# A change to a kernel

A Trainium2 kernel in Tile. Each change is traced through the code before it is run; then its result is given, and at the end why.

## The inputs

From the reference program:

~~~python
D_MODEL = 2048
BATCH = 1
SEQ = 512
DEPTH = 1
GDN_HEADS = 8
GDN_HEAD_DIM = 128
GDN_CONV = 4
GDN_CHUNK = 64
GDN_QK = GDN_HEADS * GDN_HEAD_DIM
GDN_V = GDN_HEADS * GDN_HEAD_DIM
GDN_CONV_CH = 2 * GDN_QK + GDN_V
MLA_HEADS = 8
QK_NOPE = 128
QK_ROPE = 64
V_HEAD = 128
Q_LORA = 512
KV_LORA = 512
ROPE_THETA = 10000.0
Q_BLOCK = 128
MAX_POS_OFFSET = 1024
MIX_WIDTH = GDN_V + MLA_HEADS * V_HEAD
D_FF = ((8 * D_MODEL + 3 * 256 - 1) // (3 * 256)) * 256
EPS = 1e-6
IN_WIDTH = GDN_CONV_CH + GDN_V + 2 * GDN_HEADS + Q_LORA + KV_LORA + QK_ROPE
IN_SPLITS = (
    GDN_CONV_CH,
    GDN_CONV_CH + GDN_V,
    GDN_CONV_CH + GDN_V + GDN_HEADS,
    GDN_CONV_CH + GDN_V + 2 * GDN_HEADS,
    GDN_CONV_CH + GDN_V + 2 * GDN_HEADS + Q_LORA,
    GDN_CONV_CH + GDN_V + 2 * GDN_HEADS + Q_LORA + KV_LORA,
)
kernel_name = "hymba_gdn_mla_swiglu_layer"
_drawn_inputs = setup_inputs
def setup_inputs(seed: int = 0) -> dict:
    key = jax.random.key(seed)
    ks = jax.random.split(key, 20)
    L = DEPTH
    f32 = jnp.float32
    def nrm(k, shape, fan_in):
        return jax.random.normal(k, shape, f32) * fan_in ** -0.5
    def gain(k, shape):
        return 1.0 + 0.02 * jax.random.normal(k, shape, f32)
    x = jax.random.normal(ks[0], (BATCH, SEQ, D_MODEL), f32)
    offsets = jax.random.randint(ks[1], (BATCH, 1), 0, MAX_POS_OFFSET, dtype=jnp.int32)
    positions = offsets + jnp.arange(SEQ, dtype=jnp.int32)[None, :]
    attn_norm_w = gain(ks[2], (L, D_MODEL))
    w_in = nrm(ks[3], (L, D_MODEL, IN_WIDTH), D_MODEL)
    conv_w = nrm(ks[4], (L, GDN_CONV, GDN_CONV_CH), GDN_CONV)
    a_log = jnp.log(jax.random.uniform(ks[5], (L, GDN_HEADS), f32, 1.0, 16.0))
    dt = jnp.exp(jax.random.uniform(ks[6], (L, GDN_HEADS), f32, math.log(1e-3), math.log(1e-1)))
    dt_bias = dt + jnp.log(-jnp.expm1(-dt))
    gdn_norm_w = gain(ks[7], (L, GDN_HEAD_DIM))
    q_norm_w = gain(ks[8], (L, Q_LORA))
    w_uq = nrm(ks[9], (L, Q_LORA, MLA_HEADS * (QK_NOPE + QK_ROPE)), Q_LORA)
    kv_norm_w = gain(ks[10], (L, KV_LORA))
    w_ukv = nrm(ks[11], (L, KV_LORA, MLA_HEADS * (QK_NOPE + V_HEAD)), KV_LORA)
    mla_out_norm_w = gain(ks[12], (L, V_HEAD))
    w_out = nrm(ks[13], (L, MIX_WIDTH, D_MODEL), MIX_WIDTH)
    ffn_norm_w = gain(ks[14], (L, D_MODEL))
    w_gate = nrm(ks[15], (L, D_MODEL, D_FF), D_MODEL)
    w_up = nrm(ks[16], (L, D_MODEL, D_FF), D_MODEL)
    w_down = nrm(ks[17], (L, D_FF, D_MODEL), D_FF)
    final_norm_w = gain(ks[18], (D_MODEL,))
    return {"x": x, "positions": positions, "attn_norm_w": attn_norm_w, "w_in": w_in,
            "conv_w": conv_w, "a_log": a_log, "dt_bias": dt_bias, "gdn_norm_w": gdn_norm_w,
            "q_norm_w": q_norm_w, "w_uq": w_uq, "kv_norm_w": kv_norm_w, "w_ukv": w_ukv,
            "mla_out_norm_w": mla_out_norm_w, "w_out": w_out, "ffn_norm_w": ffn_norm_w,
            "w_gate": w_gate, "w_up": w_up, "w_down": w_down, "final_norm_w": final_norm_w}
def setup_inputs(seed=0):
    import zlib
    import numpy as np
    out = dict(_drawn_inputs(seed))
    spreads = {}
    factors = {'gdn_norm_w': 7.977,
     'q_norm_w': 5.173,
     'kv_norm_w': 3.342,
     'mla_out_norm_w': 5.109,
     'ffn_norm_w': 4.606,
     'final_norm_w': 2.835}
    for name, (base, spread) in spreads.items():
        noise = np.random.default_rng([zlib.crc32(name.encode()), seed]).standard_normal(out[name].shape)
        drawn = base * np.exp(spread * noise) if base else spread * noise
        out[name] = __import__('jax').numpy.asarray(drawn.astype(out[name].dtype))
    for name, factor in factors.items():
        out[name] = (out[name] * factor).astype(out[name].dtype)
    return out
~~~

## The kernel

This version passes the check below. Parts that the changes do not touch are left out, as marked.

~~~python
import math
from contextlib import ExitStack
import numpy as np
import concourse.bass as bass
import concourse.tile as tile
from concourse import mybir
from concourse._compat import with_exitstack
F32 = mybir.dt.float32
F32R = mybir.dt.float32r
I32 = mybir.dt.int32
AF = mybir.ActivationFunctionType
ALU = mybir.AluOpType
AX = mybir.AxisListType
PSUM = bass.MemoryType.PSUM
P = 128
S = 512
D = 2048
NT = S // P
KD = D // P
NH = 8
DFF = 5632
NFF = DFF // P
EPS = 1e-6
ROPE_THETA = 10000.0
IN_W = 5200
# ... lines 26 to 29 left out
SCALE = 192.0 ** -0.5
ORDER = "0ppp0p1ppp01p1"
LAST = "0ppp0p1ppp01ppp1"
BASE = 16
NB = P // BASE
LEVELS = (16, 32, 64)
NEG = -1.0e30
HALF = P // 2
H = S // 2
C_UP, C_ONE, C_CAUS = (i * P for i in range(3))
C_LV = 3 * P
C_FREQ = C_LV + (len(LEVELS) - 1) * HALF
C_SGN = C_FREQ + 1
C_BLK = C_SGN + 1
C_ROW = C_BLK + NB
C_N = C_ROW + BASE
TWO_PI = 2.0 * math.pi
def _pieces():
    out, rest = [], TWO_PI
    for k in range(3):
        e = math.floor(math.log2(rest))
        q = 2.0 ** (e - 8)
        c = math.floor(rest / q) * q
        out.append(c)
        rest -= c
    out.append(float(np.float32(rest)))
    return out
PI_PARTS = _pieces()
# ... lines 58 to 75 left out
def layer_kernel(ctx: ExitStack, tc: tile.TileContext, x, positions, w_in, a_log, dt_bias, w_uq, w_ukv,
                 w_out, w_gate, w_up, w_down, final_norm_w, first, consts, out):
    nc = tc.nc
    const = ctx.enter_context(tc.tile_pool(name="const", bufs=1))
    wp = ctx.enter_context(tc.tile_pool(name="wp", bufs=3))
    ps = {}
    ps_stack = ctx.enter_context(ExitStack())
    def banks(**tags):
        ps_stack.close()
        ps.clear()
        for tag, n in tags.items():
            ps[tag] = ps_stack.enter_context(tc.tile_pool(name="ps_" + tag, bufs=n, space=PSUM, reuse_waits="tile"))
    def pbank(tag):
        return ps[tag].tile([P, S], F32, name=tag, tag=tag)
    def acc():
        return pbank("acc")
    def bank():
        return pbank("bank")
    banks(acc=4, bank=4)
    raws = {"pool": wp, "bufs": 2}
    def load_w(src, k, n, dst=None):
        raw = raws["pool"].tile([P, 1024], F32, name="raw", tag="raw", bufs=raws["bufs"])
        if dst is None:
            hi = wp.tile([P, 1024], F32R, name="whi", tag="whi")
            lo = wp.tile([P, 1024], F32R, name="wlo", tag="wlo")
        else:
            hi, lo = dst
        v = raw[:, :k * n].rearrange("p (k n) -> p k n", k=k)
        off = 0
        for part in (src if isinstance(src, list) else [src]):
            if len(part.shape) == 4:
                w = part.shape[2] * part.shape[3]
                v4 = v[:, :, off:off + w].rearrange("p k (a n) -> p k a n", a=part.shape[2])
                for j in range(k):
                    nc.sync.dma_start(v4[:, j], part[:, j])
            else:
                w = part.shape[2]
                nc.sync.dma_start(v[:, :, off:off + w], part)
            off += w
        nc.scalar.copy(hi[:, :k * n], raw[:, :k * n])
        nc.vector.tensor_tensor(out=lo[:, :k * n], in0=raw[:, :k * n],
                                in1=hi[:, :k * n].bitcast(F32), op=ALU.subtract)
        return (hi[:, :k * n].rearrange("p (k n) -> p k n", k=k),
                lo[:, :k * n].rearrange("p (k n) -> p k n", k=k))
    def mm3(ps, lh, ll, rh, rl, start, stop, further=False):
        nc.tensor.matmul(ps, lhsT=lh, rhs=rh, start=start, stop=False, skip_group_check=further)
        nc.tensor.matmul(ps, lhsT=lh, rhs=rl, start=False, stop=False, skip_group_check=further)
        nc.tensor.matmul(ps, lhsT=ll, rhs=rh, start=False, stop=stop, skip_group_check=further)
    def mm(ps, l, r, start=True, stop=True):
        nc.tensor.matmul(ps, lhsT=l, rhs=r, start=start, stop=stop)
    cst = const.tile([P, C_N], F32, name="cst")
    fst = const.tile([P, P], F32, name="fst")
    hn = const.tile([P, 4, NH], F32, name="hn")
    vec = const.tile([P, 2, P], F32, name="vec")
    rbc = const.tile([P, S], F32, name="rbc")
    nhalf = const.tile([P, 8], F32, name="nhalf")
# ... lines 132 to 135 left out
    def over_tiles(ap):
        return ap.rearrange("p (o c) -> p o c", o=1).broadcast_to([P, NT, ap.shape[1]])
    def rsq(out_ap, in_ap):
        nc.gpsimd.tensor_tensor(out=out_ap, in0=in_ap, in1=nhalf[:, :in_ap.shape[1]], op=ALU.pow)
# ... lines 140 to 142 left out
    w_out_v = w_out.rearrange("(k p) n -> p k n", p=P)
    wg_v = w_gate.rearrange("(k p) n -> p k n", p=P)
    wu_v = w_up.rearrange("(k p) n -> p k n", p=P)
    wd_v = w_down.rearrange("(k p) n -> p k n", p=P)
# ... lines 147 to 150 left out
    def pool(stack, name, bufs=1, side=None):
        return stack.enter_context(tc.tile_pool(name=name, bufs=bufs, side=side, reuse_waits="tile"))
    pool(right, "edge", side="right").tile([P, 32], F32, name="edge")
    hT_stack = right.enter_context(ExitStack())
    hpool = pool(hT_stack, "hT", side="right")
    hh = hpool.tile([P, KD, S], F32R, name="hh")
    hl = hpool.tile([P, KD, S], F32R, name="hl")
    xv = x.rearrange("(t p) d -> p t d", p=P)
    ssx = const.tile([P, NT, 20], F32, name="ssx")[:, :, 0:D // H]
    st4 = const.tile([P, 8], F32, name="st4")
    rstd = const.tile([P, NT], F32, name="rstd")
# ... lines 162 to 164 left out
    rows = xp.tile([P, 2, P], F32, name="rows", tag="rows", bufs=1)
# ... lines 166 to 170 left out
    xc = [xp.tile([P, NT, S], F32, name="xc", tag="xc") for _ in range(4)]
    for c in range(4):
        for o, n in ((0, 256), (256, 256)) if c == 0 else ((0, S),):
            nc.sync.dma_start(xc[c][:, :, o:o + n], xv[:, :, c * S + o:c * S + o + n])
        if c < 3:
            pre.append(load_w(w_in_v[:, 4 * c:4 * c + 4, 0:256], 4, 256))
    nc.sync.dma_start(cst, consts)
    vp = bank()
    nc.tensor.transpose(vp[:, P:P + 42], rows[0:42, 1, :], ident[0:42, 0:42])
    nc.vector.tensor_copy(vec[:, 1, 0:42], vp[:, P:P + 42])
    for k in range(KD):
# ... lines 182 to 187 left out
        nc.vector.scalar_tensor_tensor(out=hl[:, k, :], in0=tp, scalar=wk,
                                       in1=hh[:, k, :].bitcast(F32), op0=ALU.mult, op1=ALU.subtract)
    vp = bank()
    nc.tensor.transpose(vp[:, 0:96], rows[0:96, 0, :], ident[0:96, 0:96])
    nc.vector.tensor_copy(vec[:, 0, 0:96], vp[:, 0:96])
    for c in range(4):
        for t4 in range(NT):
            jx = xp.tile([P, S], F32, name="jx", tag="jx", bufs=1)
# ... lines 196 to 200 left out
    def rows_of(pl_, col, dst, tag, bufs=1, spare=0):
        dg = pl_.tile([P, S + spare], F32, name="dg", tag=tag, bufs=bufs)
        dg = dg[:, 0:S].rearrange("p (t c) -> p t c", t=NT)
        rp = bank()
        for t4 in range(NT):
            nc.vector.tensor_scalar(out=dg[:, t4, :], in0=ident, scalar1=col[:, t4:t4 + 1], scalar2=None,
                                    op0=ALU.mult)
            mm(rp[:, t4 * P:(t4 + 1) * P], ones, dg[:, t4, :])
        if dst is not None:
            nc.vector.tensor_copy(dst, rp)
        return rp
    rows_of(xp, rstd, rbc, "dg")
    rstd2 = const.tile([P, NT], F32, name="rstd2")
# ... lines 214 to 222 left out
    mixg = pool(mix_stack, "mixg").tile([P, NH, S], F32, name="mixg")
    mla_left = left.enter_context(ExitStack())
    cp = pool(mla_left, "cp")
    cqh = cp.tile([P, NT, S], F32R, name="cqh")
    cql = cp.tile([P, NT, S], F32R, name="cql")
    cosT = cp.tile([P, S], F32, name="cosT")
    sinT = cp.tile([P, S], F32, name="sinT")
    kr = [cp.tile([P, S], F32R, name=f"kr{f}") for f in range(2)]
    gd_stack = left.enter_context(ExitStack())
    gd = pool(gd_stack, "gd", bufs=2)
    dram = gd_stack.enter_context(tc.tile_pool(name="dram", bufs=2, space=bass.MemoryType.DRAM))
    def t4view(ap):
        return ap.rearrange("p (t c) -> p t c", t=NT)
    def split(dst_h, dst_l, src, w=None):
        if w is None:
            nc.scalar.copy(dst_h, src)
            nc.vector.tensor_tensor(out=dst_l, in0=src, in1=dst_h.bitcast(F32), op=ALU.subtract)
        else:
            nc.scalar.mul(dst_h, src, w)
            nc.vector.scalar_tensor_tensor(out=dst_l, in0=src, scalar=w, in1=dst_h.bitcast(F32),
                                           op0=ALU.mult, op1=ALU.subtract)
    def rotate(src, his, los, t1, t2):
        nc.vector.tensor_tensor(out=t1, in0=src, in1=cosT, op=ALU.mult)
        for b in range(4):
            o, i = slice(b * 32, b * 32 + 32), slice((b ^ 1) * 32, (b ^ 1) * 32 + 32)
            nc.vector.tensor_tensor(out=t2[o], in0=src[i], in1=sinT[i], op=ALU.mult)
        nc.gpsimd.tensor_tensor(out=t1, in0=t1, in1=t2, op=ALU.add)
        for f in range(2):
            split(his[f], los[f], t1[64 * f:64 * f + 64])
    def row(name, bufs=2):
        return gd.tile([P, S], F32, name="s_" + name, tag=name, bufs=bufs)
    ba = gd.tile([P, NT, 16], F32, name="ba", tag="ba", bufs=1)
    def narrow():
        a = acc()
        for kk in range(2):
            ks = slice(8 * kk, 8 * kk + 8)
            wh, wl = load_w([w_in_v[:, ks, KR0:KR0 + 64], w_in_v[:, ks, BA0:BA0 + 16]], 8, 80)
            for j in range(8):
                k = 8 * kk + j
                mm3(a[0:80, :], wh[:, j, :], wl[:, j, :], hh[:, k, :], hl[:, k, :], k == 0, k == KD - 1)
        n80 = row("es")
# ... lines 264 to 272 left out
    sc = gd.tile([P, 10, NT, NH], F32, name="sc", tag="sc", bufs=1)
    ea, tt_, ab, e_, z_, pl, beta, g_, gc, dec = (sc[:, i] for i in range(10))
    egc = gd.tile([P, NT, NH], F32, name="egc", tag="egc", bufs=1)
    egl = gd.tile([P, NT, NH], F32, name="egl", tag="egl", bufs=1)
    def perhead(row):
        return hn[:, row:row + 1, :].broadcast_to([P, NT, NH])
    gT = gd.tile([40, S], F32R, name="gT", tag="gT", bufs=1)
    sel = const.tile([40, NH], F32R, name="sel")
    def gates():
# ... lines 282 to 310 left out
        nc.scalar.activation(egl, glp, AF.Exp)
        nc.vector.tensor_tensor(out=dec, in0=glp, in1=gc, op=ALU.subtract)
        nc.scalar.activation(dec, dec, AF.Exp)
        tg = bank()
# ... lines 315 to 317 left out
        nc.scalar.copy(gT[0:8], tg[0:8, :])
        nc.vector.tensor_tensor(out=gT[32:40], in0=tg[0:8, :], in1=gT[0:8].bitcast(F32), op=ALU.subtract)
        nc.vector.tensor_copy(sel, ident[0:40, 0:8])
        nc.vector.tensor_copy(sel[32:40], ident[32:40, 32:40])
    def rotary_tables():
        pos = gd.tile([P, S], I32, name="pos", tag="kbe", bufs=1)
# ... lines 324 to 331 left out
        nc.vector.tensor_scalar(out=nq, in0=ang, scalar1=1.0 / TWO_PI, scalar2=m1, op0=ALU.mult, op1=ALU.add)
        nc.vector.tensor_scalar(out=nq, in0=nq, scalar1=m1, scalar2=None, op0=ALU.subtract)
        nc.vector.tensor_scalar(out=nq_h, in0=nq, scalar1=m2, scalar2=None, op0=ALU.add)
        nc.vector.tensor_scalar(out=nq_h, in0=nq_h, scalar1=m2, scalar2=None, op0=ALU.subtract)
        nc.vector.tensor_tensor(out=nq, in0=nq, in1=nq_h, op=ALU.subtract)
        for cpart in PI_PARTS:
            for part in (nq_h, nq):
# ... lines 339 to 346 left out
    def project(hp, pre=()):
        heads[hp] = [{"kq": gd.tile([P, 2, S], F32, name="kq", tag="kq")} for _ in range(2)]
        for part in range(4):
            accs = [acc() for _ in range(2)]
            c0 = part * 1024 + hp * 256
            for kk in range(4):
                if part == 0 and kk < len(pre):
                    wh, wl = pre[kk]
                else:
                    wh, wl = load_w(w_in_v[:, 4 * kk:4 * kk + 4, c0:c0 + 256], 4, 256)
                for f in range(2):
                    for j in range(4):
                        k = 4 * kk + j
                        fs = slice(f * P, (f + 1) * P)
                        mm3(accs[f], wh[:, j, fs], wl[:, j, fs], hh[:, k, :], hl[:, k, :], k == 0, k == KD - 1)
                if kk == 1:
                    yield
            for f in range(2):
                hd = heads[hp][f]
                if part == 3:
                    zt = gd.tile([P, S], F32, name="zt", tag="zt")
# ... lines 368 to 372 left out
                u = gd.tile([P, S + 4], F32, name="u", tag="u", bufs=1)
                y = gd.tile([P, S], F32, name="y", tag="y", bufs=1)
# ... lines 375 to 382 left out
                if part == 2:
                    vt = gd.tile([P, S], F32, name="vt", tag="vt", bufs=3)
                    nc.scalar.activation(vt, y, AF.Silu)
                    hd["v"] = vt
                else:
                    nc.scalar.activation(hd["kq"][:, 1 - part, :], y, AF.Silu)
            yield
    def delta(h):
        hd = heads[h // 2][h % 2]
        kT, qT, vT = hd["kq"][:, 0, :], hd["kq"][:, 1, :], hd["v"]
        def sq(name, bufs=2):
            return gd.tile([P, NT, P], F32, name=name, tag=name, bufs=bufs)
        def small(name, n=NT):
            return gd.tile([P, n], F32, name=name, tag=name)
        junk = gd.tile([P, P], F32, name="junk", tag="junk", bufs=1)
        def transposed(src):
            tp = bank()
            for t4 in range(NT):
                nc.tensor.transpose(tp[:, t4 * P:(t4 + 1) * P], src[:, t4 * P:(t4 + 1) * P], ident)
            return t4view(tp)
# ... lines 403 to 412 left out
        nc.vector.tensor_tensor(out=es, in0=t4view(gr), in1=gc[:, :, h:h + 1].broadcast_to([P, NT, P]),
                                op=ALU.subtract)
        nc.scalar.activation(es, es, AF.Abs)
        nc.scalar.activation(es, es, AF.Exp, scale=-1.0)
        qe = gd.tile([P, S], F32, name="qe", tag="qe", bufs=1)
        nc.scalar.activation(qe, gr, AF.Exp)
        for tp in range(2):
            kk = bank()
            kv = kk.rearrange("p (t a c) -> p t a c", t=2, a=2)
            for j in range(2):
                sl = slice((2 * tp + j) * P, (2 * tp + j + 1) * P)
# ... lines 424 to 430 left out
        T, R, Y = sq("T", 1), sq("R"), sq("Y", 1)
        blk = cst[:, C_BLK:C_BLK + NB].rearrange("p (o n q) -> p o n q", o=1, q=1)
        dd = gd.tile([P, NT, BASE], F32, name="dd", tag="dd", bufs=1)
        dr = dram.tile([P, NT * BASE], F32, name="dr", tag="dr")
        rep_ = gd.tile([P, BASE, NT, BASE], F32, name="rep", tag="rep", bufs=1)
        xs = gd.tile([P, BASE, NT], F32, name="xs", tag="xs", bufs=1)
        xt = gd.tile([P, BASE, NT], F32, name="xt", tag="xt", bufs=1)
# ... lines 438 to 446 left out
        for c in range(BASE - 1):
            n = BASE - 1 - c
            nc.vector.tensor_tensor(out=xt[:, c + 1:], in0=rep_[:, c + 1:, :, c],
                                    in1=xs[:, c:c + 1, :].broadcast_to([P, n, NT]), op=ALU.mult)
            nc.vector.tensor_tensor(out=xs[:, c + 1:], in0=xs[:, c + 1:], in1=xt[:, c + 1:], op=ALU.subtract)
        nc.vector.tensor_tensor(out=R.rearrange("p t (n c) -> p t n c", c=BASE),
                                in0=xs.rearrange("p r (t o) -> p t o r", o=1).broadcast_to([P, NT, NB, BASE]),
                                in1=blk.broadcast_to([P, NT, NB, BASE]), op=ALU.mult)
        def cols(ap):
            return ap.rearrange("p (t o) -> p t o", o=1).broadcast_to([P, NT, P])
# ... lines 457 to 471 left out
        for i, b in enumerate(LEVELS):
            k = HALF if b == HALF else P
            fp, zp = bank(), bank()
            for t4 in range(NT):
# ... lines 476 to 482 left out
            if k == HALF:
                nc.vector.tensor_copy(yh, zv)
            else:
                nc.vector.tensor_tensor(out=yh, in0=zv, op=ALU.mult,
                                        in1=over_tiles(cst[:, C_LV + i * HALF:C_LV + (i + 1) * HALF]))
# ... lines 488 to 490 left out
            flat = R[0:k].rearrange("p t c -> p (t c)").rearrange("p (n w b) -> p n w b", w=2, b=b)[:, :, 1, :]
            nc.vector.tensor_tensor(out=flat, in0=flat, op=ALU.subtract,
                                    in1=dp[0:k, 0:NT * HALF].rearrange("p (n b) -> p n b", b=b))
        wT = gd.tile([P, S], F32, name="wT", tag="vt", bufs=3)
# ... lines 495 to 500 left out
        for t4 in range(NT):
# ... lines 502 to 506 left out
            vn = gd.tile([P, P], F32, name="vn", tag="vn")
# ... lines 508 to 511 left out
            if t4 < NT - 1:
                mm(sp[:, P:2 * P], kdec[:, t4, :], vn)
                s_new = gd.tile([P, P], F32, name="st", tag="st")
                if st is None:
                    nc.vector.tensor_copy(s_new, sp[:, P:2 * P])
                else:
                    nc.vector.scalar_tensor_tensor(out=s_new, in0=st, scalar=egl[:, t4, h:h + 1],
                                                   in1=sp[:, P:2 * P], op0=ALU.mult, op1=ALU.add)
# ... lines 520 to 535 left out
        yield
    def latent(c0, accs):
        for pr in range(2):
            a2 = [acc() for _ in range(2)]
            for kk in range(4):
                cs = c0 + pr * 256
                wh, wl = load_w(w_in_v[:, 4 * kk:4 * kk + 4, cs:cs + 256], 4, 256)
                for f in range(2):
                    for j in range(4):
                        k = 4 * kk + j
                        fs = slice(f * P, (f + 1) * P)
                        mm3(a2[f], wh[:, j, fs], wl[:, j, fs], hh[:, k, :], hl[:, k, :], k == 0, k == KD - 1)
                if kk == 1:
                    yield
            accs += a2
            yield
    def normed(accs, w4, h_, l_, direct):
        lat = gd.tile([P, NT, S], F32, name="lat", tag="lat", bufs=1)
        lf = [lat[:, f, :] for f in range(NT)]
        ss = gd.tile([P, S], F32, name="ssl", tag="y", bufs=1)
        for f in range(NT):
# ... lines 557 to 562 left out
            else:
                s2 = gd.tile([P, S + 4], F32, name="s2l", tag="u", bufs=1)
# ... lines 565 to 569 left out
        col = gd.tile([P, 8], F32, name="col", tag="col")
# ... lines 571 to 576 left out
        for f in range(NT):
            src = accs[f] if direct else lf[f]
            nc.vector.scalar_tensor_tensor(out=lf[f], in0=src, scalar=w4[:, f:f + 1], in1=ss,
                                           op0=ALU.mult, op1=ALU.mult)
            split(h_[:, f, :], l_[:, f, :], lf[f])
    cq_ps, ckv_ps = [], []
    def dense():
        for hp in range(NH // 2):
            yield from project(hp, () if hp else pre)
        yield from latent(CQ0, cq_ps)
        normed(cq_ps, qw, cqh, cql, False)
        yield from latent(CKV0, ckv_ps)
# ... lines 589 to 595 left out
    for hp in range(NH // 2):
        d0, d1 = delta(2 * hp), delta(2 * hp + 1)
        for g in ORDER if hp < NH // 2 - 1 else LAST:
            next({"0": d0, "1": d1, "p": fill}[g], None)
    hT_stack.close()
    banks(op=1, score=3, acc=2, bank=2)
    big = pool(right, "big", side="right")
    x2h = [big.tile([P, NT, D // 2], F32, name=f"x2{h}", tag=f"b{h}") for h in range(2)]
    def x2s(t, k):
        h = k.start // (D // 2)
        return x2h[h][:, t, k.start - h * (D // 2):k.stop - h * (D // 2)]
    every = slice(0, NT)
    mix_right = right.enter_context(ExitStack())
    mgp = {"b": pool(mix_right, "mgb", side="right")}
    mla_right = right.enter_context(ExitStack())
    ckp = pool(mla_right, "ckv", side="right")
    ckh = ckp.tile([P, NT, S], F32R, name="ckh")
    ckl = ckp.tile([P, NT, S], F32R, name="ckl")
    for c in range(4):
        nc.scalar.dma_start(x2s(every, slice(c * S, (c + 1) * S)), xv[:, :, c * S:(c + 1) * S])
    def mix_group(slot):
        return tuple(mgp[slot].tile([P, 4, S], F32R, name=f"mg{n}", tag=f"mg{n}") for n in "hl")
    def gdn_group(g):
        mh, ml = mix_group("b")
        for h in range(4):
            split(mh[:, h, :], ml[:, h, :], mixg[:, 4 * g + h, :])
        return mh, ml
    def out_part(k0, mg, c, jo=None, between={}, n=S):
        ws = [load_w(w_out_v[:, k0 + 2 * kk:k0 + 2 * kk + 2, c * S:(c + 1) * S], 2, S) for kk in range(2)]
        for o in range(0, S, n):
            cs = slice(c * S + o, c * S + o + n)
            for t4 in range(NT):
                sl = slice(t4 * P, (t4 + 1) * P)
                a = acc()[:, 0:n]
                for k in range(4):
                    wh, wl = ws[k // 2]
                    mm3(a, mg[0][:, k, sl], mg[1][:, k, sl], wh[:, k % 2, o:o + n], wl[:, k % 2, o:o + n],
                        k == 0, k == 3)
                xs2 = x2s(t4, cs)
                nc.vector.tensor_tensor(out=xs2, in0=a, in1=xs2, op=ALU.add)
                if jo is not None:
                    nc.scalar.activation(jo[:, 0:n], xs2, AF.Square, accum_out=ssx[:, t4, cs.start // H:cs.start // H + 1])
                if (o, t4) in between:
                    between[o, t4]()
    mg_g = gdn_group(0)
    normed(ckv_ps, kvw, ckh, ckl, True)
    gd_stack.close()
    mgp["a"] = pool(mla_right, "mga", side="right")
    mp_ = pool(mla_left, "mla", bufs=2)
    out_part(0, mg_g, 0)
    def proj_lat(src, part, n_out):
        wh, wl = load_w(src, NT, 128 * n_out)
        res = []
        for f in range(n_out):
            a = acc()
            fs = slice(f * P, (f + 1) * P)
            for k in range(NT):
                mm3(a, wh[:, k, fs], wl[:, k, fs], part[0][:, k, :], part[1][:, k, :], k == 0, k == NT - 1)
            res.append(a)
        return res
    def q_pair(hp):
        hs = slice(2 * hp, 2 * hp + 2)
        qn = []
        for a in proj_lat(w_uq_v[:, :, hs, 0:128], (cqh, cql), 2):
            th = mp_.tile([P, S], F32R, name="qnh", tag="qnh")
            tl = mp_.tile([P, S], F32R, name="qnl", tag="qnl")
            split(th, tl, a)
            qn.append((th, tl))
        (a,) = proj_lat(w_uq_v[:, :, hs, 128:192], (cqh, cql), 1)
        qr = [mp_.tile([P, S], F32R, name="qr", tag="qr") for _ in range(2)]
        rotate(a, [qr[0][0:64], qr[1][64:128]], [qr[0][64:128], qr[1][0:64]],
               mp_.tile([P, S], F32, name="t1", tag="t1", bufs=1), mp_.tile([P, S], F32, name="t2", tag="t2", bufs=1))
        return qn, qr
    def k_pair(hp):
        kn = []
        for a in proj_lat(w_ukv_v[:, :, 2 * hp:2 * hp + 2, 0:128], (ckh, ckl), 2):
            th = mp_.tile([P, S], F32R, name="knh", tag="knh")
            tl = mp_.tile([P, S], F32R, name="knl", tag="knl")
            split(th, tl, a)
            kn.append((th, tl))
        return kn
    def v_pair(hp):
        wh, wl = load_w(w_ukv_v[:, :, 2 * hp:2 * hp + 2, 128:256], NT, 256)
        v = mp_.tile([P, NT, 256], F32, name="v", tag="v")
        for tp in range(2):
            a = acc()
            for j in range(2):
                t4 = 2 * tp + j
                sl = slice(t4 * P, (t4 + 1) * P)
                for k in range(NT):
                    mm3(a[:, j * 256:(j + 1) * 256], ckh[:, k, sl], ckl[:, k, sl], wh[:, k, :], wl[:, k, :],
                        k == 0, k == NT - 1)
            nc.scalar.copy(v[:, 2 * tp:2 * tp + 2, :].rearrange("p t c -> p (t c)"), a)
        return v
    def attend(h, qn, qr, kn, v, mg):
        rows = slice(64 * (h % 2), 64 * (h % 2) + 64)
        same, other = kr[h % 2], kr[1 - h % 2]
        nm, ssum, sso, f = (mp_.tile([P, NT], F32, name=n, tag=n) for n in ("nmx", "ssum", "sso", "fo"))
        op = pbank("op")
        for i in range(NT):
            n = max((i + 1) * P, 256)
            qs = slice(i * P, (i + 1) * P)
            sp = pbank("score")
            seq = [(qn[0][:, qs], kn[0][:, :n]), (qn[0][:, qs], kn[1][:, :n]), (qn[1][:, qs], kn[0][:, :n]),
                   (qr[:, qs], same[:, :n]), (qr[rows, qs], other[rows, :n])]
            for j, (l, r) in enumerate(seq):
                mm(sp[:, :n], l, r, j == 0, j == len(seq) - 1)
            n = (i + 1) * P
            nc.vector.tensor_tensor(out=sp[:, qs], in0=sp[:, qs], in1=causal, op=ALU.add)
            nc.vector.tensor_reduce(out=nm[:, i:i + 1], in_=sp[:, :n], op=ALU.max, axis=AX.X)
            nc.vector.tensor_scalar(out=nm[:, i:i + 1], in0=nm[:, i:i + 1], scalar1=-SCALE, scalar2=None, op0=ALU.mult)
            pr = mp_.tile([P, S], F32, name="pr", tag="pr")
            nc.scalar.activation(pr[:, :n], sp[:, :n], AF.Exp, bias=nm[:, i:i + 1], scale=SCALE,
                                 accum_out=ssum[:, i:i + 1])
            pp = bank()
            for j in range(i + 1):
                nc.tensor.transpose(pp[:, j * P:(j + 1) * P], pr[:, j * P:(j + 1) * P], ident)
            pt = mp_.tile([P, S], F32, name="pt", tag="pt")
            nc.vector.tensor_copy(pt[:, :n], pp[:, :n])
            for j in range(i + 1):
                mm(op[:, qs], pt[:, j * P:(j + 1) * P], v[:, j, (h % 2) * P:(h % 2 + 1) * P], j == 0, j == i)
        junk = mp_.tile([P, P], F32, name="junk2", tag="junk2", bufs=1)
        for t4 in range(NT):
            nc.scalar.activation(junk, op[:, t4 * P:(t4 + 1) * P], AF.Square, accum_out=sso[:, t4:t4 + 1])
        nc.vector.tensor_tensor(out=ssum, in0=ssum, in1=ssum, op=ALU.mult)
        nc.vector.tensor_scalar(out=ssum, in0=ssum, scalar1=EPS, scalar2=None, op0=ALU.mult)
        nc.vector.scalar_tensor_tensor(out=sso, in0=sso, scalar=1.0 / P, in1=ssum, op0=ALU.mult, op1=ALU.add)
        rsq(f, sso)
        on = mp_.tile([P, NT, P], F32, name="on", tag="on", bufs=1)
        for t4 in range(NT):
            nc.vector.tensor_scalar(out=on[:, t4, :], in0=op[:, t4 * P:(t4 + 1) * P], scalar1=f[:, t4:t4 + 1],
                                    scalar2=None, op0=ALU.mult)
        yield
        tp = bank()
        for t4 in range(NT):
            nc.tensor.transpose(tp[:, t4 * P:(t4 + 1) * P], on[:, t4, :], ident)
        split(mg[0][:, h % 4, :], mg[1][:, h % 4, :], tp, mw)
        yield
    mg_a = mix_group("a")
    for hp in range(NH // 2):
        qp, kn, v = q_pair(hp), k_pair(hp), v_pair(hp)
        if hp == 2:
            mg_b = mix_group("b")
        a0, a1 = (attend(2 * hp + f, qp[0][f], qp[1][f], kn[f], v, mg_a if hp < 2 else mg_b) for f in range(2))
        if hp < 2:
            if hp:
                mg_g = gdn_group(hp)
            parts = [(4 * hp, mg_g, c) for c in range(hp == 0, 4)]
        else:
            parts = [(8, mg_a, c) for c in range(2 * hp - 4, 2 * hp - 2)]
        next(a0)
        next(a1)
        out_part(*parts[0])
        next(a0)
        next(a1)
        for args in parts[1:]:
            out_part(*args)
    mla_left.close()
    mix_stack.close()
    mla_right.close()
    banks(acc=2, x=2, y=1, z=1, bank=2)
    N7 = 7
    dram2 = ctx.enter_context(tc.tile_pool(name="dram2", bufs=1, space=bass.MemoryType.DRAM))
    x2d = [dram2.tile([P, NT * S], F32, name=f"x2d{c}", tag=f"x2d{c}") for c in range(4)]
    NG = NFF // 4
    actd = [dram2.tile([P, 4 * S], F32, name=f"actd{g}", tag=f"actd{g}") for g in range(NG)]
    cb_stack = left.enter_context(ExitStack())
    cb = pool(cb_stack, "cb")
    ch = cb.tile([P, N7, KD // 2, H], F32R, name="ch")
    cl = cb.tile([P, N7, KD // 2, H], F32R, name="cl")
    tr_stack = left.enter_context(ExitStack())
    tr = pool(tr_stack, "tr")
    jo = pbank("y")
    def operands(i):
        at, bt = (tr.tile([P, 2, H], F32, name=n, tag=n, bufs=m) for n, m in (("sa", 2), ("sb", 1)))
        tt = tr.tile([P, 3, H], F32, name="sc3", tag="sc3", bufs=1)
        for k, dst in ((2 * i, at), (2 * i + 1, bt)):
            tp = bank()
            for t4 in range(NT):
                nc.tensor.transpose(tp[:, t4 * P:(t4 + 1) * P], x2s(t4, slice(k * P, (k + 1) * P)), ident)
            nc.scalar.mul(dst.rearrange("p a n -> p (a n)"), tp, fw[:, k:k + 1])
        nc.vector.tensor_tensor(out=tt[:, 0, :], in0=at[:, 1, :], in1=at[:, 0, :], op=ALU.subtract)
        nc.vector.tensor_tensor(out=tt[:, 1, :], in0=bt[:, 1, :], in1=tt[:, 0, :], op=ALU.subtract)
        nc.gpsimd.tensor_tensor(out=at[:, 1, :], in0=bt[:, 1, :], in1=at[:, 1, :], op=ALU.subtract)
        nc.gpsimd.tensor_tensor(out=tt[:, 2, :], in0=bt[:, 0, :], in1=tt[:, 1, :], op=ALU.subtract)
        for o, n, src in ((2, 2, bt), (0, 2, at), (4, 3, tt)):
            split(ch[:, o:o + n, i, :], cl[:, o:o + n, i, :], src)
    steps = [{}, {(0, 1): lambda: operands(0), (0, 3): lambda: operands(1)},
             {(0, 1): lambda: operands(2), (0, 3): lambda: operands(3)},
             {(0, 1): lambda: operands(4), (0, 3): lambda: operands(5), (H, 2): lambda: operands(6)}]
    nc.vector.memset(ssx, 0.0)
    for c in range(4):
        out_part(12, mg_b, c, jo, steps[c], H if c == 3 else S)
        nc.scalar.dma_start(x2d[c].rearrange("p (t n) -> p t n", t=NT),
                            x2s(every, slice(c * S, (c + 1) * S)))
    operands(7)
    nc.vector.tensor_reduce(out=st4[:, 0:4], in_=ssx, op=ALU.add, axis=AX.X)
    nc.vector.tensor_scalar(out=st4[:, 0:4], in0=st4[:, 0:4], scalar1=1.0 / D, scalar2=EPS,
                            op0=ALU.mult, op1=ALU.add)
    rsq(rstd, st4[:, 0:4])
    mix_right.close()
    tr_stack.close()
    gu_right = right.enter_context(ExitStack())
    gu = pool(gu_right, "gu", side="right")
    def unit(w_v, c0, dst, buf, ahead=lambda: None, first_sum="raw"):
        raw = big.tile([P, KD, 2 * P], F32, name="wraw", tag=buf)
        for kk in range(4):
            nc.sync.dma_start(raw[:, 4 * kk:4 * kk + 4, :], w_v[:, 4 * kk:4 * kk + 4, c0:c0 + 2 * P])
        rv = raw.rearrange("p (i k) (f n) -> p i k f n", k=2, f=2)
        a11, a12, a21, a22 = (rv[:, :, k, f, :] for f in range(2) for k in range(2))
        def half(tag):
            return pbank(tag)[:, 0:H]
        def sum_of(x, y, op, tag="raw"):
            t = (wp.tile([P, 1024], F32, name="raw", tag="raw", bufs=2) if tag == "raw"
                 else gu.tile([P, 1024], F32, name="sw", tag=tag))
            t = t.rearrange("p (i n) -> p i n", n=P)
            nc.vector.tensor_tensor(out=t, in0=x, in1=y, op=op)
            return t
        def product(ps_, w, m, start=False):
            hi = wp.tile([P, 1024], F32R, name="whi", tag="whi").rearrange("p (i n) -> p i n", n=P)
            lo = wp.tile([P, 1024], F32R, name="wlo", tag="wlo").rearrange("p (i n) -> p i n", n=P)
            split(hi, lo, w)
            for i in range(KD // 2):
                mm3(ps_, hi[:, i, :], lo[:, i, :], ch[:, m, i, :], cl[:, m, i, :],
                    start and i == 0, i == KD // 2 - 1, not start)
        def kept(ps_, name):
            t = gu.tile([P, H], F32, name=name, tag=name, bufs=2)
            nc.scalar.copy(t, ps_)
            return t
        def added(f, t, ps_, other):
            nc.vector.tensor_tensor(out=dst[:, f, t * H:(t + 1) * H], in0=ps_, in1=other, op=ALU.add)
        X, Z, Y = half("x"), half("z"), half("y")
        product(X, a11, 0, True)
        p1 = kept(X, "p1")
        s1 = sum_of(a21, a22, ALU.add, first_sum)
        s2 = sum_of(s1, a11, ALU.subtract, "sw")
        product(Z, a12, 2, True)
        added(0, 0, Z, p1)
        product(X, s2, 5)
        u2 = kept(X, "u2")
        product(Y, s1, 4, True)
        p5 = kept(Y, "p5")
        product(X, sum_of(a11, a21, ALU.subtract), 1)
        added(1, 1, X, p5)
        product(Y, sum_of(a12, s2, ALU.subtract), 3)
        added(0, 1, Y, u2)
        ahead()
        product(X, a22, 6)
        nc.scalar.copy(dst[:, 1, 0:H], X)
        ahead()
    def act_group(g):
        a = big.tile([P, 2, 4, S], F32R, name="ag", tag=f"b{g % 2}")
        ah, al = a[:, 0], a[:, 1]
        v = actd[g].rearrange("p (k n) -> p k n", n=S)
        for o in (0, 2):
            dst = tuple(t_[:, o:o + 2, :].rearrange("p k n -> p (k n)") for t_ in (ah, al))
            load_w(v[:, o:o + 2, :], 2, S, dst)
        return ah, al
    def down_w(g, c, kk):
        return load_w(wd_v[:, 4 * g + 2 * kk:4 * g + 2 * kk + 2, c * S:(c + 1) * S], 2, S)
    ws0 = []
    for u in range(NFF // 2):
        g, o = divmod(u, 2)
        s = gu.tile([P, 2, S], F32, name="sg", tag="sg", bufs=2)
        def gated():
            nc.vector.tensor_tensor(out=s, in0=s, op=ALU.mult,
                                    in1=rbc.rearrange("p (o n) -> p o n", o=1).broadcast_to([P, 2, S]))
            nc.scalar.activation(s, s, AF.Silu)
        unit(wg_v, u * 2 * P, s, "b0", first_sum="raw" if u else "up")
        if u:
            gated()
        t = gu.tile([P, 2, S], F32, name="up", tag="up")
        if u == NFF // 2 - 1:
            cur = act_group(0)
            unit(wu_v, u * 2 * P, t, "b1", lambda: ws0.append(down_w(0, 0, len(ws0))))
        else:
            unit(wu_v, u * 2 * P, t, "b1")
        if u == 0:
            rows_of(gu, rstd, rbc, "dg")
            gated()
        nc.vector.tensor_tensor(out=s, in0=t, in1=s, op=ALU.mult)
        nc.scalar.dma_start(actd[g].rearrange("p (k n) -> p k n", n=S)[:, 2 * o:2 * o + 2, :], s)
    banks(bank=8)
    gu_right.close()
    cb_stack.close()
    ap_ = pool(left, "act", bufs=2)
    x2 = ap_.tile([P, NT, D], F32, name="x2b", tag="x2b", bufs=1)
    fin = ap_.tile([P, D], F32, name="fin", bufs=1)
    fh = ap_.tile([P, KD, S], F32R, name="fh", tag="fh", bufs=1)
    fl = ap_.tile([P, KD, S], F32R, name="fl", tag="fl", bufs=1)
    raws.update(pool=ap_, bufs=4)
    def x2_part(c):
        nc.sync.dma_start(x2[:, :, c * S:(c + 1) * S], x2d[c].rearrange("p (t n) -> p t n", t=NT))
    ws_last = []
    def last_w(c, kk):
        ks = slice(4 * c + 2 * kk, 4 * c + 2 * kk + 2)
        dst = tuple(t[:, ks, :].rearrange("p k n -> p (k n)") for t in (fh, fl))
        ws_last.append(load_w(wd_v[:, 4 * NG - 4 + 2 * kk:4 * NG - 2 + 2 * kk, c * S:(c + 1) * S], 2, S, dst))
    def down(g, ah, al):
        nxt = None
        for c in range(4):
            if c == 2:
                nxt = act_group(g + 1)
            cs = slice(c * S, (c + 1) * S)
            ws = ws0 if g == c == 0 else [down_w(g, c, kk) for kk in range(2)]
            if g == 0:
                x2_part(c)
            if g >= NG - 3:
                last_w(2 * (g - NG + 3) + c // 2, c % 2)
            for t4 in range(NT):
                sl = slice(t4 * P, (t4 + 1) * P)
                a = bank()
                for k in range(4):
                    wh, wl = ws[k // 2]
                    mm3(a, ah[:, k, sl], al[:, k, sl], wh[:, k % 2, :], wl[:, k % 2, :], k == 0, k == 3)
                nc.vector.scalar_tensor_tensor(out=x2[:, t4, cs], in0=a, scalar=rstd[:, t4:t4 + 1],
                                               in1=x2[:, t4, cs], op0=ALU.mult, op1=ALU.add)
        return nxt
    for g in range(NG - 1):
        if g == NG - 2:
            nc.sync.dma_start(fin, final_norm_w.rearrange("(o d) -> o d", o=1).broadcast_to([P, D]))
        cur = down(g, *cur)
    prev = cur
    out_v = out.rearrange("(t p) d -> p t d", p=P)
    ws = ws_last
    ah, al = prev
    for t4 in range(NT):
        sl = slice(t4 * P, (t4 + 1) * P)
        s1 = ap_.tile([P, 2], F32, name="s1f", tag="s1f")
        ys = []
        for c in range(4):
            cs = slice(c * S, (c + 1) * S)
            a = bank()
            for k in range(4):
                wh, wl = ws[2 * c + k // 2]
                mm3(a, ah[:, k, sl], al[:, k, sl], wh[:, k % 2, :], wl[:, k % 2, :], k == 0, k == 3)
            nc.vector.scalar_tensor_tensor(out=x2[:, t4, cs], in0=a, scalar=rstd[:, t4:t4 + 1],
                                           in1=x2[:, t4, cs], op0=ALU.mult, op1=ALU.add)
            jf = ap_.tile([P, S], F32, name="jf", tag="jf", bufs=1)
            nc.scalar.activation(jf, x2[:, t4, cs], AF.Square, accum_out=ssx[:, t4, c:c + 1])
            y = ap_.tile([P, S], F32, name="yf", tag="sg", bufs=4)
            nc.vector.tensor_tensor(out=y, in0=x2[:, t4, cs], in1=fin[:, cs], op=ALU.mult)
            ys.append(y)
        nc.vector.tensor_reduce(out=s1[:, 0:1], in_=ssx[:, t4, 0:4], op=ALU.add, axis=AX.X)
        nc.vector.tensor_scalar(out=s1[:, 0:1], in0=s1[:, 0:1], scalar1=1.0 / D, scalar2=EPS,
                                op0=ALU.mult, op1=ALU.add)
        rsq(s1[:, 1:2], s1[:, 0:1])
        for c in range(4):
            if c % 2:
                nc.scalar.mul(ys[c], ys[c], s1[:, 1:2])
            else:
                nc.vector.tensor_scalar(out=ys[c], in0=ys[c], scalar1=s1[:, 1:2], scalar2=None, op0=ALU.mult)
            nc.sync.dma_start(out_v[:, t4, c * S:(c + 1) * S], ys[c])
_INS = ["x", "positions", "w_in", "a_log", "dt_bias", "w_uq", "w_ukv", "w_out", "w_gate", "w_up", "w_down"]
_NORMS = ["attn_norm_w", "ffn_norm_w", "q_norm_w", "kv_norm_w", "gdn_norm_w", "mla_out_norm_w"]
def _first(inputs):
    f = np.zeros((P, 3, P), np.float32)
    f[:, 0, :] = np.eye(P)
    f[0:96, 1, :] = np.asarray(inputs["conv_w"])[0].reshape(96, P)
    f[0:42, 2, :] = np.concatenate([np.asarray(inputs[n])[0].reshape(-1, P) for n in _NORMS])
    return f
def kernel(**inputs):
    import concourse.bacc as bacc
    from concourse.bass_utils import run_bass_kernel_spmd
    nc = bacc.Bacc("TRN2", target_bir_lowering=False, num_devices=1)
    arrays = {f"in_{n}": np.ascontiguousarray(inputs[n])[0] for n in _INS}
    arrays["in_positions"] = arrays["in_positions"][None]
    arrays["in_final_norm_w"] = np.ascontiguousarray(inputs["final_norm_w"])
    arrays["in_first"] = _first(inputs)
    arrays["in_consts"] = _constants()
    args = [nc.dram_tensor(n, a.shape, mybir.dt.from_np(a.dtype), kind="ExternalInput").ap()
            for n, a in arrays.items()]
    args.append(nc.dram_tensor("out_0", (S, D), F32, kind="ExternalOutput").ap())
    with tile.TileContext(nc) as tc:
        layer_kernel(tc, *args)
    r = run_bass_kernel_spmd(nc, [arrays], core_ids=[0])
    return r.results[0]["out_0"].reshape(1, S, D)
~~~

## The check

Each version is built for the chip and then run in the instruction-level simulator with its race detector on. The run must end, and the outputs must be finite and agree with the reference within bounds. A version can fail by a data race, a semaphore race, a deadlock, NaN or inf, wrong values, a read of memory that it has not written, or a refusal by the build. The simulator fills memory that was never written with NaN and refuses most reads of bytes that still belong to an earlier tile. Tile gives a tile its slot at its first write; tiles of one tag take their slots in the order in which the code first writes them, while other ready work may be reordered; a deadlock over slots is found when the kernel is built.

## Change 1, to the kernel above

~~~diff
--- before.py
+++ after.py
@@ -797,7 +797,7 @@
     tr_stack.close()
     gu_right = right.enter_context(ExitStack())
     gu = pool(gu_right, "gu", side="right")
-    def unit(w_v, c0, dst, buf, ahead=lambda: None, first_sum="raw"):
+    def unit(w_v, c0, dst, buf, ahead=lambda: None, first_sum="raw", third_sum="raw"):
         raw = big.tile([P, KD, 2 * P], F32, name="wraw", tag=buf)
         for kk in range(4):
             nc.sync.dma_start(raw[:, 4 * kk:4 * kk + 4, :], w_v[:, 4 * kk:4 * kk + 4, c0:c0 + 2 * P])
@@ -807,7 +807,7 @@
             return pbank(tag)[:, 0:H]
         def sum_of(x, y, op, tag="raw"):
             t = (wp.tile([P, 1024], F32, name="raw", tag="raw", bufs=2) if tag == "raw"
-                 else gu.tile([P, 1024], F32, name="sw", tag=tag))
+                 else gu.tile([P, 1024], F32, name="sw", tag=tag, bufs=2 if tag == "sg" else None))
             t = t.rearrange("p (i n) -> p i n", n=P)
             nc.vector.tensor_tensor(out=t, in0=x, in1=y, op=op)
             return t
@@ -835,7 +835,7 @@
         u2 = kept(X, "u2")
         product(Y, s1, 4, True)
         p5 = kept(Y, "p5")
-        product(X, sum_of(a11, a21, ALU.subtract), 1)
+        product(X, sum_of(a11, a21, ALU.subtract, third_sum), 1)
         added(1, 1, X, p5)
         product(Y, sum_of(a12, s2, ALU.subtract), 3)
         added(0, 1, Y, u2)
@@ -861,7 +861,7 @@
             nc.vector.tensor_tensor(out=s, in0=s, op=ALU.mult,
                                     in1=rbc.rearrange("p (o n) -> p o n", o=1).broadcast_to([P, 2, S]))
             nc.scalar.activation(s, s, AF.Silu)
-        unit(wg_v, u * 2 * P, s, "b0", first_sum="raw" if u else "up")
+        unit(wg_v, u * 2 * P, s, "b0", **({} if u else {"first_sum": "up", "third_sum": "sg"}))
         if u:
             gated()
         t = gu.tile([P, 2, S], F32, name="up", tag="up")
@@ -898,7 +898,9 @@
                 nxt = act_group(g + 1)
             cs = slice(c * S, (c + 1) * S)
             ws = ws0 if g == c == 0 else [down_w(g, c, kk) for kk in range(2)]
-            if g == 0:
+            if g == 0 and c:
+                x2_part(c - 1)
+            if g == 0 and c == 3:
                 x2_part(c)
             if g >= NG - 3:
                 last_w(2 * (g - NG + 3) + c // 2, c % 2)
~~~

### Trace

1. The diff, hunk by hunk.
 - `unit` gains `third_sum="raw"`.
 - `sum_of` passes `bufs=2 if tag == "sg" else None` to `gu.tile` for any tag other than "raw".
 - The third sum, `a11 - a21`, takes its tag from `third_sum`.
 - The `wg_v` call passes "up" and "sg" at u=0, and nothing at u>0.
 - In `down`, the g=0 loads of `x2` from `x2d` move: c=1, 2, 3 call `x2_part(c - 1)`, and c=3 also calls `x2_part(3)`.

2. Sizes under tag "sg". The sum tile is `[P, 1024]` F32, 4096 B per partition. `s` is `[P, 2, S]` F32, 2·512·4 = 4096 B, with `bufs=2`. The slot size and count of the tag are therefore unchanged, so no space is added.

3. Can the new "sg" tile block `s` at u=0? First writes in code order: `added(0, 0, Z, p1)` writes `s` (slot 0), and the third sum comes later (slot 1). Its only reader is `split(hi, lo, w)` inside `product(X, ..., 1)`, after which slot 1 is released. At u=1 the new `s` is first written after that, while `s` of u=0 is read by `gated()`, the final multiply and the `actd` store. Slot 1 does not depend on those. No cycle arises.

4. Does a middle trip differ? At u=5 the call expands `{}`, so both sums use "raw" as they did before. At u=21 the `wu_v` call gives `ahead` by position, ahead of the two string parameters, so the new parameter shifts nothing. The "up" sum at u=0 is read by s2's subtraction and by `split` in product 4, both before `t` is first written by the `wu_v` unit; "up" has one slot and is freed in time.

5. `bufs=None` for "sw" and "up": does it still mean the pool's count? `pool(...)` makes `gu` with bufs=1, and omitting the argument was the earlier form. The printed lines do not show the builder's default for `tile`, so no finding rests on this.

6. Operands of the third sum: two SBUF views of `raw` in, one SBUF tile out, all on `nc.vector` and all starting at partition 0. The shape `[P, 8, 128]` matches `a11` and `a21`. The new destination is legal.

7. Now the `x2` loads, run by hand for g=0.
 - c=0: `g == 0 and c` is false and `c == 3` is false, so no load is issued. The t4 loop then runs `scalar_tensor_tensor(out=x2[:, t4, cs], in0=a, ..., in1=x2[:, t4, cs])` on columns 0:512.
 - c=1: `x2_part(0)` loads 0:512, and the loop reads 512:1024.
 - c=2: `x2_part(1)` loads 512:1024, and the loop reads 1024:1536.
 - c=3: `x2_part(2)` and `x2_part(3)` load 1024:2048, and the loop reads 1536:2048.

8. Is there another writer of columns 0:512 ahead of c=0? `x2` is created by `ap_.tile([P, NT, D], ..., name="x2b")`. Its printed writers are `x2_part`, the `down` accumulation and the same accumulation in the final loop. `x2s` addresses the older `x2h` tiles under another name. The first access in code order is thus the c=0, t4=0 accumulation, whose `in1` is a part of `x2` that nothing has written.

9. Could scheduling bring `x2_part(0)` in front? Tile derives its dependences from the code's order. The later DMA writes bytes the earlier accumulation reads and writes, so it must follow it. Moving the load forward would break that order.

10. What lies in those bytes? `cb_stack.close()` comes before `ap_ = pool(left, "act", bufs=2)`. `ch` alone is 7·8·256·4 = 57344 B per partition, and `x2` needs 4·2048·4 = 32768 B. The left side is reused, so the bytes plausibly belonged to `ch`; if untouched, they would be NaN fill. Either way the read has no producer.

11. Consequences if that read were let through: the c=1 load overwrites columns 0:512 and discards the g=0 partial sum there. The same happens to 512:1024 and 1024:1536. Only c=3 loads before its accumulation. The output would then lack three quarters of the first group's down product, a wrong-values fault that comes later.

12. Weighing. The "sg" reuse closes by step 3. The moved load fails on every schedule: the first accumulation of `down(0, ...)` reads `x2` ahead of any write. That precedes the lost sums of step 11. NaN is the alternative label if the read passes, but the check refuses bytes of an earlier tile, so the forecast is a read of memory never written or still holding another tile's data.

Verdict before the run: it reads memory that it has not written, or goes out of bounds (chance of passing: 2 in 100).

### Result

The version read memory that it had not written, or went out of bounds.

~~~text
RuntimeError: Attempt to read data for sbuf tensor x2b_18057 (id: 2009) accessed memory that's potentially conflicting with
  - ch_7545 (line 764, id: 937)
~~~

## Trying a fix

Steps 7, 8 and 10 found this: x2b_18057 (id 2009) is read at g=0, c=0 over bytes of ch_7545 (line 764, id 937). Each quarter needs its load before its own accumulation, so the shifted call is itself the fault; the "sg" reuse stays.

~~~diff
--- before.py
+++ after.py
@@ -899,7 +899,5 @@
             cs = slice(c * S, (c + 1) * S)
             ws = ws0 if g == c == 0 else [down_w(g, c, kk) for kk in range(2)]
-            if g == 0 and c:
-                x2_part(c - 1)
-            if g == 0 and c == 3:
+            if g == 0:
                 x2_part(c)
             if g >= NG - 3:
~~~

Each g=0 pass again loads its own 512 columns before the accumulation reads them, so no unwritten read and no overwritten partial sum remains. The third sum still takes "sg" at u=0, with two slots of 4096 B and no added space. The build already accepted that tile and its bufs=None form. The remaining risk is a race around the "sg" reuse that the stopped run had not reported. Chance of passing: 95 in 100.

The patched version passed the check.

The pass confirms that each load again precedes its accumulation, and that the "sg" sum at u=0 works alongside it; the patched version was not run on a chip. The patch cures the fault with no order beyond what the accumulation needs. It gives up the later `x2` loads entirely and keeps the "sg" reuse. The printed lines show no other place to mend.

## Why change 1 failed

An accumulation in place reads its destination, so every byte of `in1` needs a writer earlier in code order; the check's stated rule refuses unwritten or foreign bytes. Before the change, `x2_part(c)` in the same trip supplied that writer.

A chip would be harmed too (not run): the first three sums would start from leftover bytes, and the later loads would overwrite the g=0 sums of columns 0:1536, so that product would be missing there.

The trace in hindsight. The forecast was right. Step 7 decided it, with step 8: no load at c=0, and no other printed writer of `x2` before the accumulation. The result settles step 10's "plausibly belonged to `ch`", since the message names `ch`. Steps 2 to 6 cleared the "sg" change; the patched version keeps that code and passes, which also shows that the build accepts step 5's `bufs=None`. Step 11's second fault, the lost g=0 sums, would have shown only if the read had been let through; restoring each load to its own trip removes it as well. Recounted: 57344 and 32768 bytes and the column ranges hold.

To carry over. When a load is delayed by a trip inside a loop that accumulates in place, run the first trip by hand and check that the bytes read as `in1` have been written before that trip's read, and that the later load does not overwrite a sum already made.
